# A change to a kernel

A Trainium2 kernel in raw Bass. Each change is traced through the code before it is run; then its result is given, and at the end why.

## The inputs

From the reference program:

~~~python
D_MODEL = 1024
BATCH = 1
SEQ = 256
DEPTH = 4
CHUNK = 64
N_MIXERS = 3
A_HEADS = 16
A_HEAD_DIM = D_MODEL // A_HEADS
A_LEFT_CHUNKS = 8
A_BAND = (A_LEFT_CHUNKS + 1) * CHUNK
A_REL_CLIP = 128
B_HEADS = 4
B_KEY_DIM = D_MODEL // 2
B_VAL_DIM = D_MODEL
B_HK = B_KEY_DIM // B_HEADS
B_HV = B_VAL_DIM // B_HEADS
B_GATE_RANK = 16
B_GATE_TAU = 16.0
C_HEADS = 8
C_HEAD_DIM = D_MODEL // (2 * C_HEADS)
C_Q_BLOCK = 128
T5_BUCKETS = 32
T5_MAX_DIST = 128
FFN_HIDDEN = ((8 * D_MODEL + 3 * 256 - 1) // (3 * 256)) * 256
DN_ALPHA = (2.0 * DEPTH) ** 0.25
DN_BETA = (8.0 * DEPTH) ** -0.25
N_A = (DEPTH + 2) // 3
N_B = (DEPTH + 1) // 3
N_C = DEPTH // 3
LN_EPS = 1e-5
RMS_EPS = 1e-6
DEPTH_2 = 1
N_MEM = 256
A_HEADS_2 = 8
A_HEAD_DIM_2 = 64
A_WIDTH = A_HEADS_2 * A_HEAD_DIM_2
IDX_HEADS = 8
IDX_DIM = 64
TOPK_MAX = 256
Q_BLOCK = 128
CONV_WIDTH = 512
CONV_K = 3
X_HEADS = 4
X_HEAD_DIM = D_MODEL // X_HEADS
D_FF = 2816
ROPE_THETA = 10000.0
EPS = 1e-6
_drawn_inputs = setup_inputs
def setup_inputs(seed=0):
    out = dict(first_inputs(seed))
    for name, value in second_inputs(seed + 1).items():
        if name != "x":
            out[name + "_2"] = value
    return out
def setup_inputs(seed=0):
    import zlib
    import numpy as np
    out = dict(_drawn_inputs(seed))
    spreads = {}
    factors = {'a_rel_bias': 4.552,
     'b_b_g': 3.72,
     'b_g_norm': 6.476,
     'c_lam_q2': 3.849,
     'c_lam_k2': 2.903,
     'c_g_norm': 7.308,
     'ffn2_pre_g_2': 2.928,
     'ffn2_post_g_2': 4.27}
    for name, (base, spread) in spreads.items():
        noise = np.random.default_rng([zlib.crc32(name.encode()), seed]).standard_normal(out[name].shape)
        drawn = base * np.exp(spread * noise) if base else spread * noise
        out[name] = __import__('jax').numpy.asarray(drawn.astype(out[name].dtype))
    for name, factor in factors.items():
        out[name] = (out[name] * factor).astype(out[name].dtype)
    return out
~~~

## The kernel

This version passes the check below. Parts that the changes do not touch are left out, as marked.

~~~python
import math
from contextlib import ExitStack
import numpy as np
import concourse.bass as bass
from concourse import mybir
F32 = mybir.dt.float32
F32R = mybir.dt.float32r
ALU = mybir.AluOpType
ACT = mybir.ActivationFunctionType
AX = mybir.AxisListType
P = 128
D = 1024
S = 256
NB = S // P
KD = D // P
CH = 64
# ... lines 17 to 29 left out
A_H = 16
C_H = 8
# ... lines 32 to 38 left out
HEADS = (0, 2, 1, 3)
# ... lines 40 to 43 left out
    def next(self, *events):
        self.count += self.step
        for event in events:
            if self.counting:
                assert event not in self.value, event
                self.value[event] = self.count
            assert self.value[event] == self.count, event
        return self.sem, self.step
    def at(self, event):
        return self.sem, (self.value.get(event, 1) if self.counting else self.value[event])
# ... lines 54 to 66 left out
def build_program(nc, ins, out):
    with ExitStack() as ctx:
# ... lines 69 to 75 left out
        psum_full = signal("psum_full")
        turned = signal("turned")
        w_hi_full = signal("w_hi_full")
        x_hi_full = signal("x_hi_full")
        act_step = signal("act_step")
        w_lo_full = signal("w_lo_full")
        x_lo_full = signal("x_lo_full")
        dve_step = signal("dve_step")
        pool_step = signal("pool_step")
# ... lines 85 to 103 left out
        xT = [sbuf("xT_hi", [P, KD, S], F32R), sbuf("xT_lo", [P, KD, S], F32R)]
        ident = sbuf("ident", [P, P])
# ... lines 106 to 111 left out
        bank = [ctx.enter_context(nc.psum_tensor(f"bank{i}", [P, 1024], F32)) for i in range(4)]
        def half(i):
            return bank[i // 2][:, 512 * (i % 2):512 * (i % 2) + 512]
        units, first = [], {}
        def unit(w, row0, rows, c0, cols):
            src = w[row0:row0 + rows, c0:c0 + cols].rearrange("(t p) c -> p t c", p=P)
            units.append((src, rows // P, cols))
        def units_cols(w, c0, n, rows=D):
            for c in range(n):
                unit(w, 0, rows, c0 + c * 256, 256)
        def units_rows(w, rows, c0=0):
# ... lines 123 to 134 left out
        for st in STAGES:
# ... lines 136 to 146 left out
            elif st == "c":
                units_qkv(ins["c_w_qkv"][0])
                units_rows(ins["c_w_o"][0], D)
            elif st[0] == "f":
                w = ins["ffn_w_gate_up"][int(st[1])]
                units_ffn(w, 0, w, FF, ins["ffn_w_down"][int(st[1])])
            elif st[0] == "g":
                n = f"ffn{st[1]}"
                units_ffn(ins[f"{n}_w1_2"][0], 0, ins[f"{n}_w3_2"][0], 0, ins[f"{n}_w2_2"][0])
            elif st == "d":
                w = ins["w_in_2"][0]
                units_rows(w, D, 0)
                unit(w, 0, D, 1024, 200)
# ... lines 160 to 167 stand in the diff
                units_cols(w, 0, 4)
                units_rows(w, D, D)
                units_cols(ins["xattn_w_q_2"][0], 0, 4)
                units_rows(ins["xattn_w_o_2"][0], D)
        def parts(n):
            _, tiles, cols = units[n]
            return [x[n % SPLIT_SLOTS][:, 0:tiles * cols].rearrange("p (t c) -> p t c", c=cols) for x in (w_hi, w_lo)]
        def unit_halves(n):
            _, tiles, cols = units[n]
            return slice(0, tiles // 2 * cols), slice(tiles // 2 * cols, tiles * cols)
# ... lines 178 to 202 left out
        class Gla:
            def __init__(self, scope):
                arr = lambda name, shape: sbuf(f"b_{name}", shape, scope=scope)
                self.qT, self.kT = arr("qT", [P, 4, S]), arr("kT", [P, 4, S])
                self.v, self.rs = arr("v", [P, NB, D]), arr("silu_r", [P, NB, D])
                self.z, self.la, self.t1 = arr("gate", [P, 4, S]), arr("log_a", [P, 4, S]), arr("tmp", [P, 4, S])
                self.keep = arr("keep", [P, S])
                self.dec = arr("decay", [P, 4, S // CH])
                self.kd = arr("k_dec", [P, NB, 4, P])
                self.state = arr("state", [P, 2, 4, 256])
                self.g1, self.g2, self.bg = arr("g1", [P, KD, 16]), arr("g2", [16, 512]), arr("bg", [P, 4])
                self.low = arr("low", [16, S])
                self.gn = arr("gn", [P, 256])
        class Dsa:
            def __init__(self, scope):
                arr = lambda name, shape, dt=F32: sbuf(f"d_{name}", shape, dt, scope)
# ... lines 219 to 225 stand in the diff
                self.aT = [arr(f"oT_{k}", [P, 4, S], F32R) for k in ("hi", "lo")]
                self.top8 = arr("top8", [P, 8])
                self.cw = arr("conv_w", [P, 4, 3])
                self.sig = arr("sig_ga", [P, KD, S])
                self.relu = self.soft.p[:, 1]
                flat = self.rope[:, :, :].rearrange("p b n -> p (b n)")
                self.gate_b = flat[:, 0:4 * S].rearrange("p (t n) -> p t n", n=S)
                self.gate_c = flat[:, 4 * S:4 * S + 4 * (S + 2)].rearrange("p (t n) -> p t n", n=S + 2)
                self.sigb = work[:, :, :].rearrange("p b d -> p (b d)").rearrange("p (t n) -> p t n", n=S)
        class Cross:
            def __init__(self, scope):
                arr = lambda name, shape, dt=F32: sbuf(f"x_{name}", shape, dt, scope)
                self.mT = [arr("memT_hi", [P, KD, S], F32R), arr("memT_lo", [P, KD, S], F32R)]
# ... lines 239 to 241 left out
        at = {}
        mem_scope = ExitStack()
        for st in STAGES:
# ... lines 245 to 270 left out
        acc = [[half(2 * b + c) for c in range(2)] for b in range(NB)]
        closing = {}
        for st in STAGES:
# ... lines 274 to 283 left out
        before = dict(zip(STAGES, ("in", *STAGES[:-1])))
# ... lines 285 to 300 left out
        def with_fills(jobs, start, fills):
            left = list(start)
# ... lines 303 to 314 left out
        order_d = with_fills(4, [("F", i) for i in range(14, 28)], lambda n, left: {-2: 1, -1: 4}.get(n, 2))
        jobs_gb = [(g, b) for g in range(4) for b in range(NB)]
        jobs_bg = [(b, g) for b in range(NB) for g in range(2)]
        def tensor_program(e):
# ... lines 319 to 321 left out
                for k in banks:
                    for s, event in emptied[k]:
                        e.wait_ge(*s.at(event))
                    emptied[k] = []
            def take(u, t):
                part = u, 2 * t // units[u][1]
# ... lines 328 to 345 stand in the diff
                    width = min(512, cols - 512 * c)
                    if width <= 0:
                        continue
                    for t in range(tiles):
                        if later and t == 4:
                            later()
                        take(u, t)
                        for i, (ai, wi) in enumerate(PASSES):
                            mm = e.matmul(psums[c][:, 0:width], x[ai][:, k0 + t, b * P:(b + 1) * P], w[wi][:, t, 512 * c:512 * c + width],
                                          start=opens and t == 0 and i == 0, stop=closes and t == tiles - 1 and i == 2)
                if events:
                    mm.then_inc(*psum_full.next(*events))
            def turn(src, key, banks, tiles, ready):
                for q in range(0, tiles, 4):
                    n = min(4, tiles - q)
                    bk = banks[(q // 4) % len(banks)]
# ... lines 362 to 364 left out
                    for j in range(n):
                        tr = e.transpose(half(bk)[:, j * P:(j + 1) * P], src[:, (q + j) * P:(q + j + 1) * P], ident[:, :])
                    tr.then_inc(*turned.next((key, q // 4)))
# ... lines 368 to 378 left out
            def x_ready(st, b, q):
                e.wait_ge(*x_lo_full.at(((before[st], b), q)))
            def ext_products(*keys):
                for key in keys:
                    bk = ext_bank[key]
                    e.wait_ge(*tables_full[key].at(key))
                    clear(bk)
                    if key == "c":
                        mm = e.matmul(half(bk)[0:C_H, :], tab_c, sel_c, start=True, stop=True)
                    else:
                        for k, n in enumerate((P, P, 1)):
                            mm = e.matmul(half(bk)[0:A_H, :], tab_a[int(key[1])][0:n, k, :], sel_a[0:n, k, :], start=k == 0, stop=k == 2)
                    mm.then_inc(*psum_full.next(("ext", key)))
                    emptied[bk] = [(dve_step, ("ext", key))]
            def opening(st, x, ready, second, evacuated):
                u0 = first[st] if st != "x" else first[st] + 4
                clear(0, 1)
                for s in range(4):
                    if s % 2 == 0:
                        ready(0, s // 2)
                    if s == 3:
                        second()
                    rows(u0 + s, x, 0, 2 * s, acc[0], s == 0, s == 3, [(st, "open", 0)] if s == 3 else [])
                clear(2, 3)
                for s in range(4):
                    if s % 2 == 0:
                        ready(1, s // 2)
                    rows(u0 + s, x, 1, 2 * s, acc[1], s == 0, s == 3, [("unit", u0 + s)] + [(st, "open", 1)] * (s == 3))
# ... lines 407 to 414 stand in the diff
                if not done:
                    clear(*range(base, base + 4))
                for s in range(total):
# ... lines 418 to 429 stand in the diff
                            between.pop(0)()
                        if c == 1 and s == left[1][-1]:
# ... lines 432 to 438 stand in the diff
                        emptied[base + 2 * b + c] = [(dve_step, (st, "freed", b, c))]
            def ffn(st):
                f, u0 = at[st], first[st]
                for b in range(NB):
                    x_ready(st, b, 0)
                    clear(2 * b, 2 * b + 1)
                    for k in range(4):
                        ps = half(2 * b + k % 2)[:, 256 * (k // 2):256 * (k // 2) + 256]
                        names = [("unit", u0 + k)] if b else []
                        if k >= 2:
                            names.append((st, "gu"[k - 2], b))
                        rows(u0 + k, xT, b, 0, [ps], True, True, names, later=(lambda: x_ready(st, b, 1)) if k == 0 else None)
# ... lines 451 to 464 left out
                def ready(s, b):
                    if s < 2:
                        e.wait_ge(*x_lo_full.at(((st, "late", 1), 0)))
                    else:
                        e.wait_ge(*x_lo_full.at((st, "h", s)))
                close(st, f.hT, ready)
            def turn_p(st, n, slots, blocks):
                soft = at[st].soft
                e.wait_ge(*dve_step.at((st, "p", n)))
                for kb in range(blocks):
                    clear(6 + kb)
                    for i in range(slots):
                        tr = e.transpose(half(6 + kb)[:, i * P:(i + 1) * P], soft.p[:, n % 2, i, kb * P:(kb + 1) * P], ident[:, :])
                    tr.then_inc(*turned.next((st, "p", n, kb)))
                    emptied[6 + kb] = [(act_step, (st, "pT", n, kb))]
            def heads_to_rows(st, n, b, values_of):
                ps = half(6)[:, 0:2 * P].rearrange("p (t n) -> p t n", n=P)
                for sl in range(4):
                    pos = slice(64 * (HEADS[sl] % 2), 64 * (HEADS[sl] % 2) + 64)
                    for kb in range(b + 1):
                        mm = e.matmul(ps[pos, HEADS[sl] // 2, :], values_of(kb, HEADS[sl]), at[st].soft.pT[:, n % 2, kb, sl, :],
                                      start=kb == 0, stop=kb == b)
                mm.then_inc(*psum_full.next((st, "values", n)))
                emptied[6] = [(x_lo_full, (st, "o", n))]
            def mixer_ac(st):
# ... lines 490 to 498 left out
                def out_ready(s, b):
                    e.wait_ge(*x_lo_full.at(((st, "o", 2 * s + b), 0) if st == "c" else (st, "o", 2 * s + b)))
                for what, n in order_qk:
# ... lines 502 to 505 left out
                    elif what == "score":
# ... lines 507 to 510 left out
                        for sl in range(4):
# ... lines 512 to 515 left out
                            mm = e.matmul(half(4 + sl // 2)[:, 256 * (sl % 2):256 * (sl % 2) + nk],
# ... lines 517 to 521 left out
                    elif what == "values":
# ... lines 523 to 530 left out
                        if st == "c":
                            for q in range(2):
                                for kb in range(b + 1):
                                    mm = e.matmul(half(6)[:, q * P:(q + 1) * P], a.soft.pT[:, n % 2, kb, q, :],
# ... lines 535 to 548 left out
            def mixer_b():
# ... lines 550 to 558 left out
                for k in range(KD):
                    mm = e.matmul(half(4)[0:16, 0:S], m.g1[:, k, :], xf[:, k, :], start=k == 0, stop=k == KD - 1)
# ... lines 561 to 567 left out
                for h in range(4):
                    mm = e.matmul(bank[3][:, 256 * h:256 * h + 256], m.g2[:, h * P:(h + 1) * P], m.low[:, :], start=True, stop=True)
# ... lines 570 to 583 left out
                for b in range(NB):
                    clear(4 + b)
                    for h in range(4):
                        tr = e.transpose(half(4 + b)[:, h * P:(h + 1) * P], m.kT[:, h, b * P:(b + 1) * P], ident[:, :])
                    tr.then_inc(*turned.next((st, "kd", b)))
                    emptied[4 + b] = [(act_step, (st, "kd", b))]
                def chunk_kv(n):
# ... lines 591 to 596 left out
                    for h in range(4):
                        mm = e.matmul(bank[2 + n % 2][:, 256 * h:256 * h + 256], m.kd[at_rows, b, h, :], m.v[at_rows, b, 256 * h:256 * h + 256],
                                      start=True, stop=True)
                    mm.then_inc(*psum_full.next((st, "kv", n)))
                    emptied[b0] = emptied[b0 + 1] = [(dve_step, (st, "state", n))]
                def readout(n):
# ... lines 603 to 608 left out
                    for h in range(4):
                        mm = e.matmul(bank[b][at_rows, 256 * h:256 * h + 256], m.qT[:, h, n * CH:(n + 1) * CH], m.state[:, n % 2, h, :],
                                      start=True, stop=True)
                    mm.then_inc(*psum_full.next((st, "read", n)))
# ... lines 613 to 625 left out
                def ready(s, b):
                    e.wait_ge(*x_lo_full.at(((st, "o", b), 1)))
                close(st, xT, ready)
            def mixer_d():
                st, m, u0 = "d", at["d"], first["d"]
                opening(st, xT, lambda b, q: x_ready(st, b, q), lambda: hand_on(before[st], 1), lambda c: act_step)
                for b in range(NB):
                    clear(4 + b)
                    rows(u0 + 4, xT, b, 0, [half(4 + b)], True, True, [(st, "rest", b)] + ([("unit", u0 + 4)] if b else []))
                    emptied[4 + b] = [(act_step, (st, "rest", b))]
                def step(i):
                    c = i // 2
                    half_F(u0 + 5 + c, i % 2, xT, 0, c % 4)
                    if i % 2:
                        emptied[c % 4] = [(dve_step if c in (10, 11) else act_step, (st, "F", c))]
                def to_features(b):
                    e.wait_ge(*dve_step.at((st, "rope", b)))
                    for k, c0 in enumerate((0, 640)):
                        clear(4 + k)
                        for t in range(4):
# ... lines 646 to 655 stand in the diff
                to_features(0)
                step(4)
                step(5)
                to_features(1)
                e.wait_ge(*act_step.at((st, "k", 1, 1)))
                i = 6
                for b in range(NB):
                    nk = P * (b + 1)
                    for g in range(2):
                        clear(4, 5)
                        for sl in range(4):
                            h = 4 * g + HEADS[sl]
                            pos = slice(64 * (h % 2), 64 * (h % 2) + 64)
                            mm = e.matmul(half(4 + sl // 2)[:, 256 * (sl % 2):256 * (sl % 2) + nk], m.qiT[pos, h // 2, b * P:(b + 1) * P], m.kiT[pos, 0:nk],
                                          start=True, stop=True)
                        mm.then_inc(*psum_full.next((st, "index", b, g)))
# ... lines 672 to 676 left out
                for what, n in order_d:
# ... lines 678 to 682 left out
                    if what == "score":
                        clear(4, 5)
                        for sl in range(4):
                            h = 4 * g + HEADS[sl]
                            pos = slice(64 * (h % 2), 64 * (h % 2) + 64)
                            mm = e.matmul(half(4 + sl // 2)[:, 256 * (sl % 2):256 * (sl % 2) + nk], m.qaT[pos, h // 2, b * P:(b + 1) * P], m.kaT[pos, 0:nk],
                                          start=True, stop=True)
                        mm.then_inc(*psum_full.next((st, "score", n)))
                        emptied[4] = emptied[5] = [(dve_step, (st, "minus max", n, 3))]
                    elif what == "turn":
                        turn_p(st, n, 4, b + 1)
                    elif what == "values":
                        clear(6)
                        e.wait_ge(*act_step.at((st, "pT", n, b)))
                        heads_to_rows(st, n, b, lambda kb, h: m.proj[:, kb, 576:640])
# ... lines 698 to 716 stand in the diff
                e.wait_ge(*x_lo_full.at((("mem", 1, 4), 0)))
                for c in range(4):
                    for i in range(2):
                        half_F(u0 + c, i, m.mT, 0, c)
                    emptied[c] = [(act_step, (st, "k", c))]
                hand_on("d", 1)
# ... lines 723 to 725 left out
                for what, n in order_x:
                    if what == "F":
                        half_F(u0 + 8 + n // 2, n % 2, xT, 0, (n // 2) % 4)
# ... lines 729 to 731 left out
                    if what == "out":
                        s, b = n
                        e.wait_ge(*x_lo_full.at((st, "o", 2 * (s // 2) + b)))
# ... lines 735 to 739 left out
                    if what == "score":
                        e.wait_ge(*act_step.at((st, "q", 2 * g + 1)))
                        clear(4)
                        for q in range(2):
                            for k in range(2):
                                mm = e.matmul(half(4)[:, 256 * q:256 * q + 256], m.qT[:, 4 * g + 2 * q + k, b * P:(b + 1) * P], m.kT[:, 4 * g + 2 * q + k, :],
                                              start=k == 0, stop=k == 1)
                        mm.then_inc(*psum_full.next((st, "score", n)))
# ... lines 748 to 750 left out
                    elif what == "values":
# ... lines 752 to 755 left out
                        for q in range(2):
                            for d in range(2):
                                for kb in range(2):
                                    c0 = 256 * (2 * g + q) + d * P
                                    mm = e.matmul(half(5)[:, (2 * q + d) * P:(2 * q + d + 1) * P], m.v[:, kb, c0:c0 + P], m.soft.pT[:, n % 2, kb, q, :],
                                                  start=kb == 0, stop=kb == 1)
                        mm.then_inc(*psum_full.next((st, "values", n)))
                        emptied[5] = [(x_lo_full, (st, "o", n))]
                def ready(s, b):
                    e.wait_ge(*x_lo_full.at((st, "o", 2 * (s // 2) + b)))
# ... lines 766 to 779 left out
        def scalar_program(e):
            split = [0]
            def hi_to(n):
                while split[0] <= min(n, len(units) - 1):
                    u = split[0]
                    if u >= SPLIT_SLOTS:
                        e.wait_ge(*psum_full.at(("unit", u - SPLIT_SLOTS)))
                    e.wait_ge(*raw_full[u % RAW_SLOTS].at(u))
                    for k, sl in enumerate(unit_halves(u)):
                        e.activation(w_hi[u % SPLIT_SLOTS][:, sl], raw[u % RAW_SLOTS][:, sl], ACT.Copy).then_inc(*w_hi_full.next((u, k)))
                    split[0] += 1
            def turned_hi(dst, block, key, tiles, t0, banks, gain=None):
                for q in range(0, tiles, 4):
                    n = min(4, tiles - q)
                    ps = half(banks[(q // 4) % len(banks)])[:, 0:n * P].rearrange("p (t n) -> p t n", n=P)
                    hi = dst[0][:, t0 + q:t0 + q + n, block * P:(block + 1) * P]
# ... lines 796 to 822 left out
            def close(st, between=()):
                u0, total, _ = closing[st]
                tail = tail_of(st)
                for s in range(total):
                    if s not in tail and st not in began:
                        hi_to(u0 + s + 4)
                gather(st, 0, 0)
                gather(st, 0, 1)
                finish(st, 0)
                for step in between:
                    step()
                gather(st, 1, 0)
                if st != STAGES[-1]:
                    hand_on(st, 0)
                last = u0 + total + 3
                hi_to(last - len(tail) + 1)
                gather(st, 1, 1)
                hi_to(last - len(tail) + 2)
                finish(st, 1)
                hi_to(last)
# ... lines 843 to 942 left out
            def mixer_b():
# ... lines 944 to 975 left out
                def q_out(c):
                    e.wait_ge(*psum_full.at(("unit", u0 + 10 + c)))
                    e.activation(m.qT[:, 2 * c:2 * c + 2, :], half(c).rearrange("p (m n) -> p m n", n=S), ACT.Copy, scale=P ** -0.5).then_inc(*act_step.next((st, "q", c)))
                    hi_to(u0 + 14 + c)
                q_out(0)
                for b in range(NB):
                    e.wait_ge(*turned.at((st, "kd", b)))
                    e.activation(m.kd[:, b, :, :], half(4 + b).rearrange("p (h n) -> p h n", n=P), ACT.Copy).then_inc(*act_step.next((st, "kd", b)))
# ... lines 984 to 994 left out
            def mixer_d():
                st, m, u0 = "d", at["d"], first["d"]
                hand_on(before[st], 1)
                def evacuate(b):
                    e.wait_ge(*psum_full.at((st, "open", b)))
                    for c in range(2):
                        e.activation(m.proj[:, b, 512 * c:512 * c + 512], acc[b][c], ACT.Copy).then_inc(*act_step.next((st, "v", b, c)))
                opening_units(st, evacuate)
                hi_to(u0 + 8)
                for b in range(NB):
                    e.wait_ge(*psum_full.at((st, "rest", b)))
                    e.activation(m.proj[:, b, 1024:1224], half(4 + b)[:, 0:200], ACT.Copy).then_inc(*act_step.next((st, "rest", b)))
                def step(i):
# ... lines 1008 to 1010 left out
                    ps = half(c % 4).rearrange("p (m n) -> p m n", n=S)
                    if c not in (10, 11):
                        e.wait_ge(*psum_full.at(("unit", u0 + 5 + c)))
                        q = c % 4
                        if c < 8:
                            a = e.activation((m.sig, m.sigb)[c // 4][:, 2 * q:2 * q + 2, :], ps, ACT.Sigmoid)
                        elif c < 10:
                            a = e.activation(m.gate_c[:, 2 * (c - 8):2 * (c - 8) + 2, 2:S + 2], ps, ACT.Copy)
                        else:
                            a = e.activation(m.gate_b[:, 2 * (c - 12):2 * (c - 12) + 2, :], ps, ACT.Copy)
# ... lines 1021 to 1031 stand in the diff
                    for k, dst in enumerate((m.kaT, m.kiT)):
                        e.wait_ge(*turned.at((st, "k", b, k)))
                        e.activation(dst[:, b * P:(b + 1) * P], half(6 + k)[:, 0:P], ACT.Copy).then_inc(*act_step.next((st, "k", b, k)))
                for i in range(4):
                    step(i)
                to_features(0)
# ... lines 1038 to 1060 left out
                for what, n in order_d:
# ... lines 1062 to 1064 left out
                    b, g = jobs_bg[n]
                    if what == "score":
                        exps(st, n, 4, P * (b + 1))
                    elif what == "turn":
                        copy_pT(st, n, 4, b + 1)
                    elif what == "values":
# ... lines 1071 to 1084 stand in the diff
                close(st, [lambda b=b, t0=t0: mem_turned(b, t0) for b in range(NB) for t0 in (0, 4)])
            def mixer_x():
                st, m, u0 = "x", at["x"], first["x"]
                uo = closing[st][0]
                for c in range(4):
                    e.wait_ge(*psum_full.at(("unit", u0 + c)))
                    e.activation(m.kT[:, 2 * c:2 * c + 2, :], half(c).rearrange("p (m n) -> p m n", n=S), ACT.Copy).then_inc(*act_step.next((st, "k", c)))
                    hi_to(u0 + c + 4)
                hand_on("d", 1)
                opening_units(st, lambda b: None)
                for what, n in order_x:
                    if what == "F":
                        if n % 2:
                            c = n // 2
                            e.wait_ge(*psum_full.at(("unit", u0 + 8 + c)))
                            e.activation(m.qT[:, 2 * c:2 * c + 2, :], half(c % 4).rearrange("p (m n) -> p m n", n=S), ACT.Copy).then_inc(*act_step.next((st, "q", c)))
# ... lines 1101 to 1114 left out
            e.dma_start(sel_c, ins["c_sel_t5"]).then_inc(*tables_full["c"].next())
            e.dma_start(tab_c, ins["t5_table"]).then_inc(*tables_full["c"].next("c"))
# ... lines 1117 to 1136 left out
        def vector_program(e):
            split = [0]
            def own():
                e.wait_ge(*dve_step.last())
            def lo_to(n):
                while split[0] <= min(n, len(units) - 1):
                    u = split[0]
                    for k, sl in enumerate(unit_halves(u)):
                        h, l = w_hi[u % SPLIT_SLOTS][:, sl], w_lo[u % SPLIT_SLOTS][:, sl]
                        e.wait_ge(*w_hi_full.at((u, k)))
                        e.tensor_tensor(l, raw[u % RAW_SLOTS][:, sl], h.bitcast(F32), ALU.subtract).then_inc(*w_lo_full.next((u, k)))
                    split[0] += 1
            def lower(lo, src, hi, event):
                e.wait_ge(*x_hi_full.at(event))
                e.tensor_tensor(lo, src, hi.bitcast(F32), ALU.subtract).then_inc(*x_lo_full.next(event))
            def turned_lo(dst, block, key, tiles, t0, banks, gain=None):
                for q in range(0, tiles, 4):
                    n = min(4, tiles - q)
                    ps = half(banks[(q // 4) % len(banks)])[:, 0:n * P].rearrange("p (t n) -> p t n", n=P)
                    hi = dst[0][:, t0 + q:t0 + q + n, block * P:(block + 1) * P]
                    lo = dst[1][:, t0 + q:t0 + q + n, block * P:(block + 1) * P]
# ... lines 1158 to 1180 left out
            def gained(st, b, c):
                ps = half(closing[st][2] + 2 * b + c)
# ... lines 1183 to 1244 left out
            def close(st, between=()):
                u0, total, _ = closing[st]
                tail = tail_of(st)
                for s in range(total):
                    if s not in tail and st not in began:
                        lo_to(u0 + s + 4)
                gather(st, 0, 0)
                gather(st, 0, 1)
                finish(st, 0)
                for step in between:
                    step()
                gather(st, 1, 0)
                if st != STAGES[-1]:
                    hand_on(st, 0)
                last = u0 + total + 3
                lo_to(last - len(tail) + 1)
                gather(st, 1, 1)
                lo_to(last - len(tail) + 2)
                finish(st, 1)
                lo_to(last)
# ... lines 1265 to 1452 left out
            def mixer_d():
# ... lines 1454 to 1457 left out
                def step(i):
# ... lines 1459 to 1461 left out
                    if c in (10, 11):
                        dst = m.gate_c[:, 2 * (c - 10):2 * (c - 10) + 2, 2:S + 2]
# ... lines 1464 to 1467 left out
                def rope(b):
# ... lines 1469 to 1471 left out
                    for c0, nh in ((0, 9), (640, 9)):
                        src = m.proj[:, b, c0:c0 + 64 * nh].rearrange("p (h a n) -> p h a n", a=2, n=32)
                        dst = m.rope[:, b, c0:c0 + 64 * nh].rearrange("p (h a n) -> p h a n", a=2, n=32)
# ... lines 1475 to 1485 left out
                def top_keys(b):
# ... lines 1487 to 1497 left out
                    e.scalar_tensor_tensor(m.mask[:, b, 0:nk], m.mask[:, b, 0:nk], MASKED, m.causal[:, b, 0:nk],
                                           op0=ALU.add, op1=ALU.add).then_inc(*dve_step.next((st, "mask", b)))
# ... lines 1500 to 1505 left out
                for b in range(NB):
# ... lines 1507 to 1509 left out
                    e.wait_ge(*pool_step.at(("mem rsqrt", b)))
                    e.tensor_scalar(mem[:, b, :], mem[:, b, :], col, None, ALU.mult).then_inc(*dve_step.next(("mem", b)))
                i = 6
                for b in range(NB):
# ... lines 1514 to 1516 left out
                    for g in range(2):
                        e.wait_ge(*act_step.at((st, "relu", b, g)))
                        for sl in range(4):
                            wv = m.proj[:, b, 1216 + 4 * g + HEADS[sl]:1217 + 4 * g + HEADS[sl]]
                            own()
                            e.scalar_tensor_tensor(sc[:, 0:nk], m.relu[:, sl, 0:nk], wv, sc[:, 0:nk], op0=ALU.mult,
                                                   op1=ALU.add).then_inc(*dve_step.next(*([(st, "index", b, g)] if sl == 3 else [])))
# ... lines 1524 to 1546 left out
                e.wait_ge(*pool_step.at((st, "pad")))
                zc = m.qiT
                for k in range(4):
                    own()
                    e.tensor_scalar(zc[:, k, :], m.gate_c[:, k, 0:S], m.cw[:, k, 0:1], None, ALU.mult).then_inc(*dve_step.next())
                    for j in (1, 2):
                        own()
                        e.scalar_tensor_tensor(zc[:, k, :], m.gate_c[:, k, j:j + S], m.cw[:, k, j:j + 1], zc[:, k, :],
                                               op0=ALU.mult, op1=ALU.add).then_inc(*dve_step.next())
                own()
                e.wait_ge(*act_step.at((st, "F", 13)))
                e.tensor_tensor(zc[:, :, :], zc[:, :, :], m.gate_b[:, :, :], ALU.mult).then_inc(*dve_step.next((st, "conv")))
# ... lines 1559 to 1580 stand in the diff
                close(st, [lambda b=b, t0=t0: mem_turned(b, t0) for b in range(NB) for t0 in (0, 4)])
            def mixer_x():
                st, m, u0 = "x", at["x"], first["x"]
                uo = closing[st][0]
                lo_to(u0 + 7)
                hand_on("d", 1)
                def evacuate(b):
                    e.wait_ge(*psum_full.at((st, "open", b)))
                    for c in range(2):
                        e.tensor_copy(m.v[:, b, 512 * c:512 * c + 512], acc[b][c]).then_inc(*dve_step.next((st, "v", b, c)))
                opening_units(st, evacuate)
                for what, n in order_x:
# ... lines 1593 to 1602 left out
                    if what == "score":
                        if n == 0:
                            e.wait_ge(*pool_step.at((st, "none")))
# ... lines 1606 to 1628 left out
        def pool_program(e):
            def rsqrt(col, mean, event):
                e.wait_ge(*dve_step.at(mean))
                e.tensor_tensor(col, col, minus_half[:, 0:col.shape[1]], ALU.pow).then_inc(*pool_step.next(event))
# ... lines 1633 to 1641 left out
            def mask_bias(st):
                for b in range(NB):
                    c0 = b * P + P * (b + 1) - CH
                    e.wait_ge(*bias_full.at(st))
                    e.wait_ge(*pool_step.last())
                    ms = e.memset(at[st].bias[P - CH:P, :, c0:c0 + CH], MASKED)
                    ms.then_inc(*pool_step.next(*([(st, "bias")] * b)))
            e.memset(minus_half[:, :], -0.5).then_inc(*pool_step.next("half"))
            e.wait_ge(*pool_step.at("half"))
            for st in STAGES:
# ... lines 1652 to 1658 left out
                if st == "b":
                    keep = at[st].keep
                    e.wait_ge(*psum_full.at((before[st], "acc", 1, 1)))
                    e.wait_ge(*pool_step.last())
                    e.memset(keep[:, :], 1.0).then_inc(*pool_step.next())
                    e.wait_ge(*pool_step.last())
                    e.memset(keep[:, :].rearrange("p (n c) -> p n c", c=CH)[:, :, 0:1], 0.0).then_inc(*pool_step.next((st, "keep")))
                    for b in range(NB):
                        rsqrt(stats[:, b, 0:4], (st, "o mean", b), (st, "o rsqrt", b))
                if st == "x":
                    e.wait_ge(*psum_full.at((before[st], "acc", 1, 1)))
                    e.wait_ge(*pool_step.last())
                    e.memset(at[st].none[:, :], 0.0).then_inc(*pool_step.next((st, "none")))
                if st == "d":
                    m = at[st]
                    e.wait_ge(*act_step.at((st, "q", 1, 1)))
                    e.wait_ge(*act_step.at((st, "k", 1, 1)))
                    e.wait_ge(*pool_step.last())
# ... lines 1677 to 1682 stand in the diff
            loaded = [0]
            def loads_to(n):
                while loaded[0] <= min(n, len(units) - 1):
                    u = loaded[0]
                    src, tiles, cols = units[u]
                    if u >= RAW_SLOTS:
# ... lines 1689 to 1691 left out
            def gains(st):
# ... lines 1693 to 1696 left out
                if st in layer_norms:
# ... lines 1698 to 1700 left out
                    e.dma_start(gain_g[:, :], broadcast_row(ins[f"{name}_g"][i], D)).then_inc(*gain_g_full.next(st))
                    if prev != "in":
                        e.wait_ge(*dve_step.at((prev, "out", 1, 1)))
                    e.dma_start(gain_b[:, :], broadcast_row(ins[f"{name}_b"][i], D)).then_inc(*gain_b_full.next(st))
                else:
                    e.wait_ge(*dve_step.at((prev, "centred" if prev in layer_norms else "gained", 1, 1)))
                    e.dma_start(gain_g[:, :], broadcast_row(ins[post_norms[st][0]][0], D)).then_inc(*gain_g_full.next(st))
                    if st in pre_norms:
                        e.wait_ge(*dve_step.at((prev, "out" if prev in layer_norms else "pre", 1, 1)))
                        e.dma_start(gain_b[:, :], broadcast_row(ins[pre_norms[st]][0], D)).then_inc(*gain_b_full.next(st))
            def bias(st):
# ... lines 1712 to 1716 left out
                for b in range(NB):
                    nk = P * (b + 1)
                    for n, (head, slot, dims) in enumerate(groups):
                        src = bass.AP(tensor=ext_dram[key].tensor, offset=head * REL + S - b * P - P, ap=[[1, P], dims, [1, nk]])
                        done = [st] if b == 1 and n == len(groups) - 1 else []
                        e.dma_start(at[st].bias[:, slot:slot + heads, b * P:b * P + nk], src).then_inc(*bias_full.next(*done))
            e.dma_start(ident[:, :], ins["c_ident"]).then_inc(*ident_full.next(0))
# ... lines 1724 to 1727 left out
            for k, name in enumerate(pre_names):
                e.dma_start(pre_gain[name][:, :], ins[name]).then_inc(*columns_full.next(*(["all"] if k == 1 else [])))
            for st in STAGES:
                prev = before[st]
                loads_to(first[st] + 5)
                if st != "a0":
                    e.wait_ge(*psum_full.at((prev, "acc", 1, 1)))
                if st in ("a0", "a1", "c"):
                    bias(st)
                if st == "c":
                    a = at[st]
                    e.dma_start(a.gn[:, :], broadcast_row(ins["c_g_norm"][0], P)).then_inc(*lam_full.next())
                    for k, n in enumerate(("c_lam_q1", "c_lam_k1", "c_lam_q2", "c_lam_k2")):
                        e.dma_start(a.lam4[:, k, :], broadcast_row(ins[n][0], 64)).then_inc(*lam_full.next(*(["all"] if k == 3 else [])))
                if st == "b":
                    m = at[st]
                    e.dma_start(m.g1[:, :, :], ins["b_w_g1"][0].rearrange("(t p) n -> p t n", p=P)).then_inc(*gla_full.next())
# ... lines 1745 to 1803 left out
    ins = {n: nc.dram_tensor(n, a.shape, mybir.dt.from_np(a.dtype), kind="ExternalInput").ap() for n, a in arrays.items()}
# ... lines 1805 to 1808 left out
~~~

## The check

Each version is built for the chip and then run in the instruction-level simulator with its race detector on. The run must end, and the outputs must be finite and agree with the reference within bounds. A version can fail by a data race, a semaphore race, a deadlock, NaN or inf, wrong values, a read of memory that it has not written, or a refusal by the build. The simulator fills memory that was never written with NaN and refuses most reads of bytes that still belong to an earlier tile.

## Change 1, to the kernel above

~~~diff
--- before.py
+++ after.py
@@ -160,8 +160,9 @@
                 units_cols(w, 2760, 8)
                 units_cols(w, 1736, 4)
                 units_cols(w, 1224, 2)
-                units_cols(ins["w_a_out_2"][0], 0, 4, 512)
-                units_cols(ins["w_b_out_2"][0], 0, 4, 512)
+                for name in ("w_a_out_2", "w_b_out_2"):
+                    for c0 in (0, 512):
+                        unit(ins[name][0], 0, 512, c0, 512)
                 units_rows(ins["w_out_2"][0], D)
             else:
                 w = ins["xattn_w_kv_2"][0]
@@ -219,7 +220,6 @@
                 self.proj, self.rope = arr("proj", [P, NB, 1224]), arr("rope", [P, NB, 1216])
                 self.cs, self.causal = arr("cos_sin", [P, NB, 64]), arr("causal", [P, NB, S])
                 self.qaT, self.qiT = arr("qaT", [P, 4, S]), arr("qiT", [P, 4, S])
-                self.kk = arr("kk", [P, NB, 2 * P])
                 self.kaT, self.kiT = arr("kaT", [P, S]), arr("kiT", [P, S])
                 self.score, self.left, self.mask = arr("score", [P, NB, S]), arr("left", [P, S]), arr("mask", [P, NB, S])
                 self.soft = Soft("d", scope)
@@ -328,18 +328,20 @@
                 if part not in split_seen:
                     split_seen.add(part)
                     e.wait_ge(*w_lo_full.at(part))
-            def half_F(u, m, x, k0, bk):
+            def half_F(u, m, x, k0, bk, *events):
                 w, (_, tiles, cols) = parts(u), units[u]
-                if m == 0:
+                if m % 2 == 0:
                     clear(bk)
                 ps = half(bk).rearrange("p (m n) -> p m n", n=S)
                 for t in range(tiles):
                     take(u, t)
                     for i, (wi, ai) in enumerate(PASSES):
-                        mm = e.matmul(ps[:, m, :], w[wi][:, t, m * P:(m + 1) * P], x[ai][:, k0 + t, :],
+                        mm = e.matmul(ps[:, m % 2, :], w[wi][:, t, m * P:(m + 1) * P], x[ai][:, k0 + t, :],
                                       start=t == 0 and i == 0, stop=t == tiles - 1 and i == 2)
                 if m == cols // P - 1:
-                    mm.then_inc(*psum_full.next(("unit", u)))
+                    events += (("unit", u),)
+                if events:
+                    mm.then_inc(*psum_full.next(*events))
             def rows(u, x, b, k0, psums, opens, closes, events, halves=(0, 1), later=None):
                 w, (_, tiles, cols) = parts(u), units[u]
                 for c in halves:
@@ -407,8 +409,10 @@
                 for b in range(NB):
                     for c in range(2):
                         emptied[2 * b + c] = [(evacuated(c), (st, "v", b, c))]
-            def close(st, x, ready, done=(), between=()):
+            def close(st, x, ready, done=(), between=(), upper=None):
                 u0, total, base = closing[st]
+                def source(s):
+                    return (upper, 2 * s - 4) if upper and s >= 2 else (x, 2 * s)
                 psums = [[half(base + 2 * b + c) for c in range(2)] for b in range(NB)]
                 tail = tail_of(st)
                 between = list(between)
@@ -418,12 +422,12 @@
                     if s not in tail and (s, 1) not in done:
                         for b in range(NB):
                             ready(s, b)
-                            rows(u0 + s, x, b, 2 * s, psums[b], s == 0, False, [("unit", u0 + s)] if b else [])
+                            rows(u0 + s, source(s)[0], b, source(s)[1], psums[b], s == 0, False, [("unit", u0 + s)] if b else [])
                 left = [[s for s in tail if (s, b) not in done] for b in range(NB)]
                 for c in range(2):
                     for s in left[0]:
                         ready(s, 0)
-                        rows(u0 + s, x, 0, 2 * s, psums[0], s == 0, s == total - 1, [(st, "acc", 0, c)] if s == left[0][-1] else [], [c])
+                        rows(u0 + s, source(s)[0], 0, source(s)[1], psums[0], s == 0, s == total - 1, [(st, "acc", 0, c)] if s == left[0][-1] else [], [c])
                 for c in range(2):
                     for s in left[1]:
                         if between:
@@ -432,7 +436,7 @@
                             if st != STAGES[-1]:
                                 hand_on(st, 0)
                         ready(s, 1)
-                        rows(u0 + s, x, 1, 2 * s, psums[1], s == 0, s == total - 1,
+                        rows(u0 + s, source(s)[0], 1, source(s)[1], psums[1], s == 0, s == total - 1,
                              [("unit", u0 + s)] * c + [(st, "acc", 1, c)] * (s == left[1][-1]), [c])
                 for b in range(NB):
                     for c in range(2):
@@ -646,10 +650,11 @@
                             tr = e.transpose(half(4 + k)[:, t * P:(t + 1) * P], m.rope[:, b, c0 + t * P:c0 + (t + 1) * P], ident[:, :])
                         tr.then_inc(*turned.next((st, "q", b, k)))
                         emptied[4 + k] = [(act_step, (st, "q", b, k))]
-                    e.wait_ge(*act_step.at((st, "kk", b)))
-                    for k in range(2):
+                    for k, c0 in enumerate((512, 1152)):
                         clear(6 + k)
-                        e.transpose(half(6 + k)[:, 0:P], m.kk[:, b, k * P:(k + 1) * P], ident[:, :]).then_inc(*turned.next((st, "k", b, k)))
+                        for q in range(2):
+                            tr = e.matmul(half(6 + k)[64 * q:64 * q + 64, 0:P], m.rope[:, b, c0:c0 + 64], ident[:, :], start=True, stop=True)
+                        tr.then_inc(*turned.next((st, "k", b, k)))
                         emptied[6 + k] = [(act_step, (st, "k", b, k))]
                 for i in range(4):
                     step(i)
@@ -698,19 +703,19 @@
                 e.wait_ge(*x_lo_full.at((st, "o", 3)))
                 for c in range(4):
                     for i in range(2):
-                        half_F(u0 + 19 + c, i, m.aT, 0, c)
+                        half_F(u0 + 19 + c // 2, 2 * (c % 2) + i, m.aT, 0, c, *[(st, "a", c)] * i)
                     emptied[c] = [(dve_step, (st, "ya", c))]
                 e.wait_ge(*x_lo_full.at((st, "conv")))
                 for c in range(4):
                     for i in range(2):
-                        half_F(u0 + 23 + c, i, xT, 4, c)
+                        half_F(u0 + 21 + c // 2, 2 * (c % 2) + i, xT, 4, c, *[(st, "b", c)] * i)
                     emptied[c] = [(dve_step, (st, "yb", c))]
                 x = at["x"]
                 def mem_turn(b, t0):
                     turn(mem[:, b, t0 * P:(t0 + 4) * P], ("mem", b, t0), (2 * b + t0 // 4,), 4, [[(dve_step, ("mem", b))]])
                 def ready(s, b):
-                    e.wait_ge(*x_lo_full.at((st, "merged", min(s, 2))))
-                close(st, xT, ready, between=[lambda b=b, t0=t0: mem_turn(b, t0) for b in range(NB) for t0 in (0, 4)])
+                    e.wait_ge(*x_lo_full.at((st, "merged", s)))
+                close(st, xT, ready, between=[lambda b=b, t0=t0: mem_turn(b, t0) for b in range(NB) for t0 in (0, 4)], upper=m.aT)
             def mixer_x():
                 st, m, u0 = "x", at["x"], first["x"]
                 uo = closing[st][0]
@@ -1021,11 +1026,6 @@
                         a.then_inc(*act_step.next((st, "F", c)))
                     hi_to(u0 + 9 + c)
                 def to_features(b):
-                    e.wait_ge(*dve_step.at((st, "rope", b)))
-                    for k, c0 in enumerate((512, 1152)):
-                        for q in range(2):
-                            a = e.activation(m.kk[:, b, k * P + 64 * q:k * P + 64 * q + 64], m.rope[:, b, c0:c0 + 64], ACT.Copy)
-                    a.then_inc(*act_step.next((st, "kk", b)))
                     for k, dst in enumerate((m.qaT, m.qiT)):
                         e.wait_ge(*turned.at((st, "q", b, k)))
                         e.activation(dst[:, :, b * P:(b + 1) * P], half(4 + k).rearrange("p (t n) -> p t n", n=P), ACT.Copy).then_inc(*act_step.next((st, "q", b, k)))
@@ -1071,14 +1071,14 @@
                         values_hi(st, n, m.aT[0][:, 2 * g:2 * g + 2, b * P:(b + 1) * P], half(6)[:, 0:2 * P].rearrange("p (t n) -> p t n", n=P))
                 e.wait_ge(*dve_step.at((st, "conv")))
                 e.activation(xT[0][:, 4:8, :], m.qiT[:, :, :], ACT.Copy).then_inc(*x_hi_full.next((st, "conv")))
-                for c in range(8):
-                    hi_to(u0 + 23 + c)
-                    if c in (4, 5, 7):
-                        k = c - 4
-                        for q in ((k,) if k < 2 else (2, 3)):
-                            e.wait_ge(*dve_step.at((st, "y", q)))
-                            a = e.activation(xT[0][:, 2 * q:2 * q + 2, :], m.sigb[:, 2 * q:2 * q + 2, :], ACT.Copy)
-                        a.then_inc(*x_hi_full.next((st, "merged", min(k, 2))))
+                hi_to(u0 + 24)
+                for c in range(4):
+                    sl = slice(2 * c, 2 * c + 2)
+                    e.wait_ge(*pool_step.at((st, "y", c)))
+                    dst = xT[0][:, sl, :] if c < 2 else m.aT[0][:, 2 * c - 4:2 * c - 2, :]
+                    e.activation(dst, m.sigb[:, sl, :], ACT.Copy).then_inc(*x_hi_full.next((st, "merged", c)))
+                    if c % 2:
+                        hi_to(u0 + 25 + c // 2)
                 gain = pre_gain["mem_g_2"]
                 def mem_turned(b, t0):
                     turned_hi(at["x"].mT, b, ("mem", b, t0), 4, t0, (2 * b + t0 // 4,), gain[:, t0:t0 + 4])
@@ -1559,22 +1559,23 @@
                 lower(xT[1][:, 4:8, :], zc[:, :, :], xT[0][:, 4:8, :], (st, "conv"))
                 for c in range(4):
                     dst = m.sig[:, 2 * c:2 * c + 2, :]
-                    e.wait_ge(*psum_full.at(("unit", u0 + 19 + c)))
+                    e.wait_ge(*psum_full.at((st, "a", c)))
                     e.tensor_tensor(dst, dst, half(c).rearrange("p (m n) -> p m n", n=S), ALU.mult).then_inc(*dve_step.next((st, "ya", c)))
-                    lo_to(u0 + 23 + c)
+                    if c % 2:
+                        lo_to(u0 + 23 + c // 2)
+                def merged_lo(c):
+                    sl = slice(2 * c, 2 * c + 2)
+                    hi, lo = [xT[k][:, sl, :] if c < 2 else m.aT[k][:, 2 * c - 4:2 * c - 2, :] for k in range(2)]
+                    lower(lo, m.sigb[:, sl, :], hi, (st, "merged", c))
                 for c in range(4):
                     dst = m.sigb[:, 2 * c:2 * c + 2, :]
-                    e.wait_ge(*psum_full.at(("unit", u0 + 23 + c)))
+                    e.wait_ge(*psum_full.at((st, "b", c)))
                     e.tensor_tensor(dst, dst, half(c).rearrange("p (m n) -> p m n", n=S), ALU.mult).then_inc(*dve_step.next((st, "yb", c)))
-                    own()
-                    e.tensor_tensor(dst, dst, m.sig[:, 2 * c:2 * c + 2, :], ALU.add).then_inc(*dve_step.next((st, "y", c)))
-                    if c != 2:
-                        e.wait_ge(*x_hi_full.at((st, "merged", min(c, 2))))
-                        for q in ((c,) if c < 2 else (2, 3)):
-                            sl = slice(2 * q, 2 * q + 2)
-                            d = e.tensor_tensor(xT[1][:, sl, :], m.sigb[:, sl, :], xT[0][:, sl, :].bitcast(F32), ALU.subtract)
-                        d.then_inc(*x_lo_full.next((st, "merged", min(c, 2))))
-                    lo_to(u0 + 27 + c)
+                    if c:
+                        merged_lo(c - 1)
+                    if c % 2:
+                        lo_to(u0 + 25 + c // 2)
+                merged_lo(3)
                 gain = pre_gain["mem_g_2"]
                 def mem_turned(b, t0):
                     turned_lo(at["x"].mT, b, ("mem", b, t0), 4, t0, (2 * b + t0 // 4,), gain[:, t0:t0 + 4])
@@ -1677,6 +1678,10 @@
                     e.memset(m.gate_c[:, :, 0:2], 0.0).then_inc(*pool_step.next((st, "pad")))
                     for b in range(NB):
                         rsqrt(stats[:, b, 16:17], ("mem mean", b), ("mem rsqrt", b))
+                    for c in range(4):
+                        dst = m.sigb[:, 2 * c:2 * c + 2, :]
+                        e.wait_ge(*dve_step.at((st, "yb", c)))
+                        e.tensor_tensor(dst, dst, m.sig[:, 2 * c:2 * c + 2, :], ALU.add).then_inc(*pool_step.next((st, "y", c)))
                 for b in range(NB):
                     norm(st, b)
         def sync_program(e):
~~~

### Trace

1. The diff, in order.
- Units of `d`: the two out projections become 2+2 units of 512 rows × 512 columns, replacing 4+4 units of 256 columns.
- `Dsa`: `kk` goes.
- `half_F`: `m % 2`, plus extra events on `psum_full`.
- `close` on the tensor side: `upper`, `source(s)`.
- Tensor `to_features`: key transposes become two matmuls each, into banks 6 and 7.
- Tensor tail of `mixer_d`: units 19 to 22, events `"a"`/`"b"`, `ready` per `s`, `upper=m.aT`.
- Scalar: `kk` copies go; the merged copies split in four, waiting on `pool_step`; `hi_to` is renumbered.
- Vector: waits on `"a"`/`"b"`, the add removed, `merged_lo`, `lo_to` renumbered.
- Pool: four adds on `sigb`.

2. Unit shape. 512 rows give 4 tiles × 512 columns = 2048 elements. The passing `units_cols(w, 0, 4)` has 8 × 256 = 2048, so the slot holds it. `unit_halves` gives 0:1024 and 1024:2048, that is tiles 0-1 and 2-3. `take` computes `2 * t // 4` = 0,0,1,1, which matches.

3. Unit numbers. `d` has 4+1+8+4+2 = 19 units before these: A is 19,20, B is 21,22, `w_out` is 23..26. Does `closing["d"]` follow? The lines that fill it are left out, and so is the sync loading for `d`. No printed line fixes 27, so neither is counted as a fault.

4. `half_F` by hand. c=0: unit 19, m=0,1, bank 0; m=0 clears; m=1 posts `("d","a",0)`, and `cols // P - 1` = 3, so no unit event. c=1: m=2,3 on bank 1; 2 % 2 = 0 clears; m=3 posts `"a",1` and `("unit",19)`. c=3: unit 20, m=2,3, bank 3. Weight columns reach 512. Older callers have 256 columns and post the unit at m=1 as before. The second `start` in a bank clears only bits of a finished half; the first half's sum is already complete.

5. Key matmuls. Out `half(6+k)[64q:64q+64, 0:128]` = `rope[:, b, c0:c0+64]`.T @ ident: K=128, M=64, N=128, fp32 on both sides. Both q give the same 64 rows, the duplicate that `kk` built. Would the second `start=True` wipe the first? The PSUM page of the Trainium skill limits the clearing to the bank × the quadrants written; q=0 uses quadrants 0,1 and q=1 uses 2,3. Neither is accumulated into further anyway. Columns 512:576 and 1152:1216 lie in the ranges written by `((0, 9), (640, 9))`. The one increment sits on the second matmul, and matmuls complete in program order.

6. Waits removed with `kk`. Scalar's direct wait on `"rope"` is gone. It later writes `gate_b`/`gate_c` over rope. It first waits on `turned` for `"q"` and `"k"`, posted by a tensor queue that waited on `dve_step.at((st, "rope", b))`. The reads of rope by the new matmuls precede `"k", 1, 1`, on which Pool also waits before its pad memset. Vector's writes of `gate_c` (c=10,11) come from later tensor results. The chain holds.

7. Slot splitting. A step after F unit `u0+5+c` asks for `u0+9+c`, consistent with four split slots; c=13 brings 22. `hi_to(u0 + 24)` needs units 19,20 consumed. Does tensor need anything behind that call? Units 19 to 22 are already split, banks 0..3 clear on F events, so A finishes. Vector `lo_to(23)` at c=1 follows `"a",1`, the same increment as unit 19; `lo_to(24)` at c=3 follows unit 20. No cycle there.

8. B loop as a wait graph. c=0: vector posts yb0; Pool posts y0; scalar posts x_hi merged 0. c=1: vector posts yb1 first, then `merged_lo(0)`, then `lo_to(25)`; scalar reaches `hi_to(25)` after merged 1, which needs only y1 and yb1, then unit 21, which is the `"b",1` matmul. c=3: yb3, `merged_lo(2)`, `lo_to(26)`; scalar's `hi_to(26)` needs y3, yb3 and unit 22, all available. Then `merged_lo(3)`. Tensor in B waits only on `"conv"` and ya0..ya3. No deadlock; 26 is the last `w_out` unit, and the closing ladder begins at 27.

9. Pool adds. Operands `sigb` (a view of `work`) and `sig` are SBUF fp32, legal for Pool. yb c is later than ya c on the same in-order queue and semaphore, so one wait covers both writes. Pool's adds touch disjoint slices and same partitions, so core skew between them is harmless. Scalar waits on y c, and vector reads `sigb` only after x_hi merged c, which follows y c. The dropped `own()` guarded the add that moved. Pool's `norm` comes after and needs later vector events only.

10. Overwriting `aT`. Question: can scalar write `m.aT[0]` while A matmuls read it? `hi_to(u0 + 24)` waited on unit 20, the last A matmul. Vector writes `aT[1]` after `"a",3`. For `xT` 0:4, the last readers are F units up to 18. B matmuls read `xT` 4:8 (`k0=4`), which no merged copy overwrites now.

11. Reading in `close`. s=0,1 take xT tiles 0 and 2; s=2,3 take `aT` tiles 0 and 2. Writers: c=2 fills aT 0:2, c=3 fills 2:4, hi and lo. `ready` waits on x_lo merged s, which follows x_hi of the same slice. Feature order 0..7 is kept.

12. New lifetime: `aT` is now read during `close`, when `mT` of `x` is being written through `mem_turned`. Do they share bytes? Scope placement is left out. If both scopes began at one address, `mT` takes 2 × 8192 = 16384 B, while `proj` and `rope` alone take 9792 + 9728 = 19520 B ahead of `aT`. The remaining printed writes of `x` (`kT`, `v`, `qT`, `none`) follow tensor results of `x` or `"acc", 1, 1`, after the last `aT` read. No overlap in time is shown.

13. `work` is rewritten by the closing steps only after accumulator events, which follow x_lo merged 3, hence all reads of `sigb`. Banks 0..3 for the memory turns clear on yb c. Space shrinks by 2 KiB.

14. Weighing. No fault follows from the printed lines. The riskiest access is the scalar write into `m.aT[0]`, closed by `hi_to(u0 + 24)` through unit 20; next comes the longer life of `aT` beside `mT`. Residual doubt sits in unseen `closing` and sync lines. The forecast is that the version passes.

Verdict before the run: it passes the check (chance of passing: 83 in 100).

### Result

The version passed the check. It also gave the right result on a Trainium2 chip.

## Why change 1 passed

A near version failed with a data race:

~~~text
RaceCondition: Single-core race (core 0)
WRITE(xT_hi) without proper synchronization with prior op READ(xT_hi) which is PE instruction #10538, but this WRITE is only synchronized with PE instructions through #10523.
Prior Instruction I-12643 :  PE Matmult out=[dt.float32@bank1_set+768:[[1024, 128], [1, 256]]] in=[dt.float32r@xT_hi_set+1024:[[2048, 128], [1, 256]], dt.float32r@w_lo3_set+384:[[2048, 128], [1, 128]]] start_tensor_calc=False stop_tensor_calc=False tile_size=(128, 128) tile_position=(0, 0) 
[cut]
~~~

From that version to this one (the hunks that bear on the fault; 2 others are left out):

~~~diff
--- before.py
+++ after.py
@@ -410,6 +410,8 @@
                     for c in range(2):
                         emptied[2 * b + c] = [(evacuated(c), (st, "v", b, c))]
-            def close(st, x, ready, done=(), between=()):
+            def close(st, x, ready, done=(), between=(), upper=None):
                 u0, total, base = closing[st]
+                def source(s):
+                    return (upper, 2 * s - 4) if upper and s >= 2 else (x, 2 * s)
                 psums = [[half(base + 2 * b + c) for c in range(2)] for b in range(NB)]
                 tail = tail_of(st)
@@ -714,5 +716,5 @@
                 def ready(s, b):
                     e.wait_ge(*x_lo_full.at((st, "merged", s)))
-                close(st, xT, ready, between=[lambda b=b, t0=t0: mem_turn(b, t0) for b in range(NB) for t0 in (0, 4)])
+                close(st, xT, ready, between=[lambda b=b, t0=t0: mem_turn(b, t0) for b in range(NB) for t0 in (0, 4)], upper=m.aT)
             def mixer_x():
                 st, m, u0 = "x", at["x"], first["x"]
@@ -1074,5 +1076,6 @@
                     sl = slice(2 * c, 2 * c + 2)
                     e.wait_ge(*pool_step.at((st, "y", c)))
-                    e.activation(xT[0][:, sl, :], m.sigb[:, sl, :], ACT.Copy).then_inc(*x_hi_full.next((st, "merged", c)))
+                    dst = xT[0][:, sl, :] if c < 2 else m.aT[0][:, 2 * c - 4:2 * c - 2, :]
+                    e.activation(dst, m.sigb[:, sl, :], ACT.Copy).then_inc(*x_hi_full.next((st, "merged", c)))
                     if c % 2:
                         hi_to(u0 + 25 + c // 2)
@@ -1563,5 +1566,6 @@
                 def merged_lo(c):
                     sl = slice(2 * c, 2 * c + 2)
-                    lower(xT[1][:, sl, :], m.sigb[:, sl, :], xT[0][:, sl, :], (st, "merged", c))
+                    hi, lo = [xT[k][:, sl, :] if c < 2 else m.aT[k][:, 2 * c - 4:2 * c - 2, :] for k in range(2)]
+                    lower(lo, m.sigb[:, sl, :], hi, (st, "merged", c))
                 for c in range(4):
                     dst = m.sigb[:, 2 * c:2 * c + 2, :]
~~~

The easiest place to break is the scalar write of merged slice 2. In the near version it went to `xT[0][:, sl, :]`, tiles 4:6, while `half_F(u0 + 21 + c // 2, 2 * (c % 2) + i, xT, 4, c, ...)` reads tiles 4:8 for every c. The write waited on `pool_step.at((st, "y", c))`, which follows `(st, "yb", c)` and so `(st, "b", c)`. For c=2 that orders it behind B's matmuls for c=2, but not for c=3.

The message names the read. `xT_hi_set+1024` is tile 4, `w_lo3_set+384` is column block m=3, and `bank1_set+768` is the upper half of `half(3)`. Each i issues 12 matmuls, so if #10523 is the last of c=2 and only matmuls are numbered, #10538, 15 past it, is the third of i=1 at c=3, which agrees with the tile and column block named. The cut message does not name the writing instruction, but slice 2 is the only merged copy that covers tile 4, and a write ordered only behind c=2 fits it.

Here `dst = xT[0][:, sl, :] if c < 2 else m.aT[0][:, 2 * c - 4:2 * c - 2, :]` and its twin in `merged_lo` leave tiles 4:8 alone. The A matmuls that read `aT` all precede `(st, "b", 2)` on the tensor queue, so that chain also covers the new target; the tensor engine page says matmuls complete in program order. `source(s)` and `upper=m.aT` send `close` to the same bytes. The deciding rule, from the message, is that one engine's write must be synchronised with every earlier read by another engine of the bytes it overwrites, not only those of its own trip.

The trace in hindsight. The forecast was right. Step 10 decided it: `xT` 4:8 is read by B and overwritten by no merged copy, and `aT` is free once A is done. Step 8 is false where it says B "waits only on `"conv"` and ya0..ya3": `take` also waits on `w_lo_full` for units 21 and 22. Step 9 is false in "vector reads `sigb` only after x_hi merged c": the `yb` multiply reads it earlier. Step 14 ranked `aT[0]` riskiest; the near run failed on `xT` 4:8. Four split slots (steps 7, 8, 10), the closing ladder, Pool's `norm` (9), scope placement (12) and the rewriting of `work` (13) rested on left-out lines. The pass settles the doubts over `closing` and the sync loads, and shows no clash for `aT` beside `mT`.

To carry over. When a slice-by-slice producer overwrites the input of a matmul loop, check whether each loop trip reads all slices: an event for trip c does not order the write against the reads of trip c+1.
